# A change to a kernel

A Trainium2 kernel in raw Bass. Each change is traced through the code before it is run; then its result is given, and at the end why.

## The inputs

From the reference program:

~~~python
D_MODEL = 1024
BATCH = 1
SEQ = 256
DEPTH = 1
CHUNK = 64
Q_BLOCK = 128
SB_HEADS = 8
SB_HEAD_DIM = 64
SB_WIDTH = SB_HEADS * SB_HEAD_DIM
RW_HEADS = 8
RW_HEAD_DIM = 64
RW_WIDTH = RW_HEADS * RW_HEAD_DIM
W_LORA = 64
A_LORA = 64
G_LORA = 128
GN_EPS = RW_HEAD_DIM * 1e-5
N_BRANCH = 2
SB_COLS = 3 * SB_WIDTH
RW_COLS = 3 * RW_WIDTH + W_LORA + A_LORA + G_LORA
GATE_COLS = N_BRANCH * D_MODEL
IN_COLS = SB_COLS + RW_COLS + GATE_COLS
D_FF = ((8 * D_MODEL + 3 * 256 - 1) // (3 * 256)) * 256
RMS_EPS = 1e-6
D_MIX = D_MODEL
POOL_WIDTH = D_MIX // 4
POOL_WINDOWS = (2, 4, 8, 16)
N_POOL_GROUPS = len(POOL_WINDOWS)
POOL_GROUP_DIM = POOL_WIDTH // N_POOL_GROUPS
SSD_WIDTH = D_MIX - POOL_WIDTH
SSD_HEAD_DIM = 64
SSD_HEADS = SSD_WIDTH // SSD_HEAD_DIM
SSD_GROUPS = 4
SSD_HEADS_PER_GROUP = SSD_HEADS // SSD_GROUPS
SSD_STATE = 128
SSD_CONV = 4
SSD_CHUNK = 128
SSD_CONV_DIM = SSD_WIDTH + 2 * SSD_GROUPS * SSD_STATE
N_EXPERT_GROUPS = 4
EXPERTS_PER_GROUP = 8
TOP_K = 2
def setup_inputs(seed=0):
    out = dict(first_inputs(seed))
    for name, value in second_inputs(seed + 1).items():
        if name != "x":
            out[name + "_2"] = value
    return out
def setup_inputs(seed=0):
    import zlib
    import numpy as np
    out = dict(_drawn_inputs(seed))
    spreads = {}
    factors = {'lnx_b': 3.911, 'conv_b_2': 3.17, 'b_group_2': 8.0, 'b_router_2': 4.998, 'd_skip_2': 3.068}
    for name, (base, spread) in spreads.items():
        noise = np.random.default_rng([zlib.crc32(name.encode()), seed]).standard_normal(out[name].shape)
        drawn = base * np.exp(spread * noise) if base else spread * noise
        out[name] = __import__('jax').numpy.asarray(drawn.astype(out[name].dtype))
    for name, factor in factors.items():
        out[name] = (out[name] * factor).astype(out[name].dtype)
    return out
~~~

## The kernel

This version passes the check below. Parts that the changes do not touch are left out, as marked.

~~~python
import numpy as np
import concourse.bass as bass
from concourse import mybir
from contextlib import ExitStack
F32 = mybir.dt.float32
F32R = mybir.dt.float32r
U8 = mybir.dt.uint8
I32 = mybir.dt.int32
ALU = mybir.AluOpType
ACT = mybir.ActivationFunctionType
AX = mybir.AxisListType
P = 128
SEQ = 256
NT = SEQ // P
D = 1024
# ... lines 16 to 26 left out
EPS = 1e-6
# ... lines 28 to 39 left out
EF = 512
KE = EF // P
# ... lines 42 to 57 left out
CONST, NCONST = const_layout()
# ... lines 59 to 127 left out
    for mm in RW_ORDER:
# ... lines 129 to 135 left out
    for mm in range(2):
# ... lines 137 to 228 left out
        for name, w, first, last in buffers:
# ... lines 230 to 245 left out
def build(nc, A, out):
    BANK = plan_banks()
    ctx = ExitStack()
    with ctx:
        sems = {}
        def S(name):
            if name not in sems:
                sems[name] = ctx.enter_context(nc.semaphore(name))
            return sems[name]
        start = {}
        def sb(name, shape, dt=F32):
            start[name] = -(-nc.sbuf_base // 32) * 32
            return ctx.enter_context(nc.sbuf_tensor(name, shape, dt))
        def rounded(name, shape, buffer, words=0):
            return nc.alloc_sbuf_tensor_at(name, [P] + shape, F32R, offset=start[buffer] + 4 * words)
        con = sb("con", [P, NCONST])
        lvl = sb("lvl", [P, 2 * LEVELS * P], U8)
        parcol = sb("parcol", [P, PARBLOCK[-1]])
        xres = sb("xres", [P, NT, D])
        hT = sb("hT", [P, KD, SEQ])
        small = sb("small", [P, 616])
# ... lines 267 to 271 left out
        bank = [ctx.enter_context(nc.psum_tensor(f"bank{b}", [P, 512], F32)) for b in range(8)]
# ... lines 273 to 287 left out
        ss, ms, sd, rstd = ([tiny(4) for _ in range(7)] for _ in range(4))
# ... lines 289 to 291 left out
        gss, gms, spare, b_perm, slot_gate = tiny(8), tiny(8), tiny(3), tiny(16), tiny(1)
# ... lines 293 to 303 left out
        g1, g2, wua, gup, npost, fpost, fin = (B(n) for n in ("g1", "g2", "wua", "gup", "npost", "fpost", "fin"))
# ... lines 305 to 318 left out
        hi, hi_rw = ([rounded(f"{b}_high{n}", [SLOT], "arena", where[f"{b}{n}"][0]) for n in range(3)] for b in ("hi", "hrw"))
        fh, fT_lo = (rounded(n, [KF, SEQ], "arena", where[b][0]) for n, b in (("f_high", "fh"), ("f_low", "fT")))
        hT_hi = {n: rounded(f"h{n}_high", [KD, SEQ], "arena", where[f"hh{n}"][0]) for n in (0, 1, 2, 3)}
        hT0_lo, hT3_lo = (rounded(f"h{n}_low", [KD, SEQ], "arena", where[f"hl{n}"][0]) for n in (0, 3))
        osb_hi, osb_lo, orw_hi, orw_lo = (rounded(n, [PAIRS, SEQ], "arena", where[b][0]) for n, b in (
            ("osb_high", "osbh"), ("osb_low", "osb"), ("orw_high", "orwh"), ("orw_low", "orw")))
        hT_lo, ring_lo = rounded("h_low", [KD, SEQ], "hT"), rounded("ring_low", [RING, SLOT], "ring")
        merged_hi = rounded("merged_high", [KD, SEQ], "arena", where["mgh"][0])
        merged_lo = [rounded(f"merged_low{n}", [4, SEQ], "arena", where[f"gates{n}"][0]) for n in range(2)]
# ... lines 328 to 333 left out
        ys, ysq, mixT, gtmp = B("ys", NT), B("ysq", NT), B("mixT", KD), B("gtmp")
        ew = B("ew", 3)
        sa, ac, acT = B("sa", NT), B("ac", NT), B("acT", NT, KE)
        lg, gate, rs = B("lg", NT), B("gate", NT), B("rs")
        posq, gateq, onew, square_out = B("posq"), B("gateq"), B("onew", NT, 2), B("xh")[:, 0:D]
        hg = hT
# ... lines 340 to 346 stand in the diff
            if turn:
                pe.wait_ge(bank_free[b], turn)
            return bank[b]
        def full(key):
            return bank_full[BANK[key][0]], 1
        def filled(eng, key):
            b, turn = BANK[key]
            eng.wait_ge(bank_full[b], turn + 1)
            return bank[b]
# ... lines 356 to 369 left out
        for c, last in enumerate((("qk", 1), ("qk", 3), ("v", 1))):
# ... lines 371 to 379 left out
        stream("sb_out", [(0, cols(A["w_sb_out"][0], 0, D))], ("sem", "sb_used", 1))
# ... lines 381 to 398 left out
        for n, (key, parts, last) in enumerate(W):
# ... lines 400 to 445 left out
        out_tok = out[0].rearrange("(i p) d -> p i d", p=P)
        block = ctx.enter_context(nc.Block())
        @block.sync
        def _(sp):
            sp.dma_start(xres[:, :, :], x_tok).then_inc(S("x_in"), 16)
            def parameters(t):
                a = 0
                for name, r in PAR[t]:
                    src = A[name].rearrange("x y z -> (x y z)") if len(A[name].shape) == 3 else \
                        A[name].rearrange("x y -> (x y)")
                    sp.dma_start(parrow[a:a + r, t, :], src.rearrange("(r c) -> r c", c=P)).then_inc(S(f"par_in{t}"), 16)
                    a += r
            parameters(0)
            sp.dma_start(con[:, 0:P], A["consts"][:, 0:P]).then_inc(S("ident_in"), 16)
            freed_by = {}
            def bcast(dst, src, n):
                return sp.dma_start(dst, src.partition_broadcast(P)).then_inc(S(n), 16)
            for n, (key, parts, last) in enumerate(W):
                r = n % RING
                if n == 2:
                    sp.dma_start(con[:, P:NCONST], A["consts"][:, P:NCONST]).then_inc(S("con_in"), 16)
                    for t in range(1, NPAR):
                        parameters(t)
                if n == 3:
                    sp.dma_start(wua[0:64, :], A["w_up"][0]).then_inc(S("small_in"), 16)
                    sp.dma_start(wua[64:128, :], A["a_up"][0]).then_inc(S("small_in"), 16)
                    sp.dma_start(gup[:, :], A["g_up"][0]).then_inc(S("small_in"), 16)
                    sp.dma_start(B("lvlf"), A["levels"]).then_inc(S("lvl_in"), 16)
# ... lines 474 to 478 left out
                if key == ("ada", 3):
                    bcast(dtb, A["dt_bias_2"][0], "router_in")
                    sp.dma_start(wgr[:, :, 0:EG], A["w_group_2"][0].rearrange("(p k) c -> p k c", p=P)).then_inc(S("router_in"), 16)
                    sp.dma_start(wgr[:, :, EG:36], A["w_router_2"][0].rearrange("(p k) c -> p k c", p=P)).then_inc(S("router_in"), 16)
# ... lines 483 to 488 left out
                for c0, src in parts:
                    k, w = src.shape[1], src.shape[2]
                    dst = ring[:, r, c0:c0 + k * w].rearrange("p (k c) -> p k c", k=k)
                    sp.dma_start(dst, src).then_inc(slot_full[r], 16)
# ... lines 493 to 503 left out
            sp.wait_ge(S("gms"), NT)
            drained(sp, ("pm",))
            for x in (1, 0):
                if x == 0:
                    for r in range(RING):
                        filled(sp, freed_by[r])
                for c in range(KD // 2):
                    load_w13(0, c, x)
                for c in range(KE // 2):
                    load_w2(0, 0, c, x)
            sp.wait_ge(S("xn"), 8)
            for c in range(KE // 2):
                for x in range(2):
                    load_w2(1, 1, c, x)
            def next_w13(p):
                for c in range(KD // 2):
                    sp.wait_ge(S("w13_used"), p * 4 + (c + 1))
                    for x in range(2):
                        load_w13(p + 1, c, x)
            def next_w2(p, q, used):
                for c in range(KE // 2):
                    sp.wait_ge(S("w2_used"), used + (c + 1))
                    for x in range(2):
                        load_w2(p + 2, q, c, x)
            with sp.Fori(0, EP // 2 - 2) as it:
                for q in range(2):
                    next_w13(it * 2 + q)
                    next_w2(it * 2 + q, q, it * 4 + 2 * q)
            next_w13(EP - 4)
            next_w2(EP - 4, 0, 2 * (EP - 4))
            next_w13(EP - 3)
# ... lines 535 to 543 stand in the diff
            ident = K("ident")
            def keep_busy(ps, n):
                for _ in range(n):
                    mm(ps[:, 0:512], ident, con[:, 0:512], start=True, stop=True)
            def norm_transposes(s):
                for kk in range(4):
                    ps = write(pe, ("hT", s, kk))
                    if kk == 0:
                        keep_busy(ps, (0, 7, 10, 4)[s])
                    for k2 in range(2):
                        for i in range(NT):
# ... lines 555 to 557 left out
                            last = nc.tensor.transpose(ps[:, (k2 * NT + i) * P:(k2 * NT + i + 1) * P],
                                                       xn[s][:, i, k * P:(k + 1) * P], ident)
# ... lines 560 to 609 left out
            def to_columns(t):
# ... lines 611 to 613 left out
                nc.tensor.transpose(ps[:, 0:rows], parrow[0:rows, t, :], ident[0:rows, 0:rows]).then_inc(*full(("par", t)))
# ... lines 615 to 740 left out
            for j in range(2):
                gate_ps = write(pe, ("ga", j))
                for h in range(4 * j, 4 * j + 4):
# ... lines 744 to 755 left out
                    mm(ps[:, SEQ:SEQ + P], K("neg_suffix"), rz[:, h, SEQ:SEQ + P], start=False, stop=True,
                       skip_group_check=True).then_inc(*full(("l", h)))
# ... lines 758 to 760 left out
            for p in range(PAIRS):
# ... lines 762 to 765 left out
                for h in range(2):
                    d = DH * h
                    n = 2 * p + h
                    mm(ps[d:d + DH, 0:SEQ], vtok[:, 0, n * DH:(n + 1) * DH], az[:, n, 0:SEQ], start=True, stop=False,
                       skip_group_check=True)
# ... lines 771 to 991 left out
            for g in range(GRP):
                o, c0 = 64 * (g % 2), SEQ * (g // 2)
                mm(ps[o:o + 64, c0:c0 + SEQ], u[:, 0, g * 64:(g + 1) * 64], band[:, g, 0:SEQ], start=(g < 2), stop=False,
                   skip_group_check=True)
# ... lines 996 to 1083 left out
            keep_busy(ps, 5)
# ... lines 1085 to 1092 left out
                uses = max(t for bb, t in BANK.values() if bb == b) + 1
                pe.wait_ge(bank_free[b], uses)
            def clear_sums():
                pe.wait_ge(S("zero"), 1)
# ... lines 1097 to 1102 stand in the diff
                    for i in range(NT):
                        for x in (x_hi, x_lo):
                            last = mm(b[:, (k % 2) * SEQ:(k % 2 + 1) * SEQ], x[:, i, k * P:(k + 1) * P], one[:, i, :],
                                      start=(i == 0 and x is x_hi), stop=(i == NT - 1 and x is x_lo))
                    if k % 2:
                        last.then_inc(S("gathered"), 1)
            def both(b, x):
                return bank[b][x * CAP:(x + 1) * CAP, 0:512]
            def hidden(p, q, quads):
                pe.wait_ge(S("hg"), quads * 4)
                if not isinstance(p, int) or p > 0:
                    pe.wait_ge(S("ac_turned"), p)
                    pe.wait_ge(S("w_turned"), p)
# ... lines 1116 to 1123 left out
            def turn_ac(p):
                pe.wait_ge(S("ac"), p + 1)
                for f in range(KE):
                    last = nc.tensor.transpose(bank[6][:, f * P:(f + 1) * P], ac[:, 0, f * P:(f + 1) * P], ident)
                last.then_inc(S("turns"), 1)
            def turn_weights(q, quads):
                pe.wait_ge(S("onew"), quads)
                for i in range(NT):
                    last = nc.tensor.transpose(bank[7][:, i * P:(i + 1) * P], onew[:, i, q, :], ident)
                last.then_inc(S("w_turns"), 1)
            def expert_out(p, q, turn):
# ... lines 1135 to 1148 stand in the diff
                        for y in (y_hi[n], y_lo[:, n, :]):
                            last = mm(bank[2 * i + n][:, 0:512], oneT[:, i * P:(i + 1) * P], y, start=False, stop=False,
                                      skip_group_check=True)
                    if isinstance(p, int) and p == EP - 1:
                        last.then_inc(S("summed"), 1)
            keep_busy(bank[4], 5)
            pe.wait_ge(S("crowded"), 1)
            many = pe.value_load(crowded[0:1, 0:1])
            with pe.If(many > 0):
                clear_sums()
                with pe.Fori(0, EP // 2) as two:
                    for q in range(2):
# ... lines 1161 to 1163 left out
                        for x in range(2):
                            for i in range(NT):
                                for half in range(2):
                                    for k in range(KD):
                                        last = mm(bank[4 + 2 * i + half][:, 0:512], hT[:, k, i * P:(i + 1) * P],
                                                  w13s[x][:, k, half * EF:(half + 1) * EF], start=(k == 0), stop=(k == KD - 1))
                                    last.then_inc(S("hidden"), 1)
                            for i in range(NT):
                                pe.wait_ge(S("act_out"), it * 4 + (2 * x + i + 1))
                                for f in range(KE):
                                    last = nc.tensor.transpose(bank[4 + 2 * i][:, f * P:(f + 1) * P],
                                                               ac[:, i, f * P:(f + 1) * P], ident)
                                last.then_inc(S("turns"), 1)
                            for c in range(KE // 2):
                                pe.wait_ge(w2_full[q][c], two * 32 + 32)
                            for i in range(NT):
                                pe.wait_ge(S("turned"), it * 4 + (2 * x + i + 1))
                                for n in range(2):
                                    for f in range(KE):
                                        last = mm(bank[2 * i + n][:, 0:512], acT[:, i, f, :],
                                                  w2s[q][x][f // 2][:, f % 2, n * 512:(n + 1) * 512],
                                                  start=False, stop=False, skip_group_check=True)
                                if x == 1:
                                    last.then_inc(*((S("w13_used"), 4) if i == 0 else (S("w2_used"), 2)))
            with pe.Else():
                pe.wait_ge(S("x_split"), NT)
                pe.wait_ge(S("one"), 1)
# ... lines 1191 to 1197 stand in the diff
                with pe.Fori(0, EP // 2 - 1) as it:
                    p = it * 2 + 1
                    hidden(p, 1, it + 1)
                    pe.wait_ge(S("one"), it + 2)
                    pe.wait_ge(S("y_slots"), p * 2)
# ... lines 1203 to 1215 left out
                    expert_out(p, 0, it + 1)
                hidden(EP - 1, 1, EP // 2)
                combine(EP - 2)
# ... lines 1219 to 1224 stand in the diff
            A_ = nc.scalar.activation
            def bcast(dst, src, n):
                return act.dma_start(dst, src.partition_broadcast(P)).then_inc(S(n), 16)
            squares = [0]
            def next_square():
                if squares[0]:
                    act.wait_ge(S("sq"), squares[0])
                squares[0] += 1
            def pre_norm(n, ready, dump):
                for i in range(NT):
                    ready(i)
                    next_square()
                    A_(dump, xres[:, i, :], ACT.Square, accum_out=ss[n][:, i:i + 1]).then_inc(S("sq"), 1)
            def root(n):
                act.wait_ge(S("ms"), n + 1)
                A_(sd[n][:, 0:NT], ms[n][:, 0:NT], ACT.Sqrt).then_inc(S("sd"), 1)
            def load_root(n):
                act.wait_ge(S("sd"), 1)
                A_(spare[:, n:n + 1], sd[0][:, 0:1], ACT.Sqrt)
            def transposed(s, scale, bias):
                for kk in (0, 2):
                    ps = filled(act, ("hT", s, kk))
                    for k2 in range(2):
                        k = 2 * kk + k2
                        kw = {"bias": bias(k)} if bias else {}
                        ins = A_(hT[:, k, :], ps[:, k2 * SEQ:(k2 + 1) * SEQ], ACT.Identity, scale=scale(k), **kw)
                    ins.then_inc(*free(("hT", s, kk)))
            def post_norm(n, name):
                for j in range(4):
# ... lines 1254 to 1256 left out
                    A_(junk[:, 0:512], ps[:, :], ACT.Square, accum_out=ss[n][:, 2 * i + half:2 * i + half + 1]
                       ).then_inc(S("sq"), 1)
                root(n)
            def high_parts(n):
# ... lines 1261 to 1264 left out
                for a in range(2):
                    f = slice(a * words // 2, (a + 1) * words // 2)
                    A_(high_of(n)[:, f], ring[:, r, f], ACT.Copy).then_inc(S("high"), 1)
# ... lines 1268 to 1275 left out
            pre_norm(0, lambda i: act.wait_ge(S("x_in"), 16), junk)
# ... lines 1277 to 1281 left out
            A_(hT_hi[0][:, :, :], hT[:, :, :], ACT.Copy).then_inc(S("h0_high"), 1)
# ... lines 1283 to 1290 left out
            for j in RW_ORDER:
# ... lines 1292 to 1302 left out
                elif j == 3:
# ... lines 1304 to 1310 left out
                    for jj in range(2):
                        ps = filled(act, ("lg", jj))
                        A_(gT[:, 2 * jj:2 * jj + 2, :].rearrange("p a b -> p (a b)"), ps[:, :], ACT.Copy).then_inc(*free(("lg", jj)))
                    act.wait_ge(S("kk_raw"), 1)
                    A_(tmp, kkT, ACT.Square).then_inc(S("kk_sq"), 1)
                elif j == 0:
                    ps = filled(act, ("kn",))
                    A_(nmr[0:HEADS, :], ps[0:HEADS, 0:SEQ], ACT.Sqrt).then_inc(*free(("kn",)))
# ... lines 1319 to 1321 left out
            A_(aT, cum, ACT.Exp, scale=DECAY).then_inc(S("e_inc"), 1)
            A_(lw, lw, ACT.Exp, scale=DECAY).then_inc(S("e_exc"), 1)
            A_(tmp, cum, ACT.Exp, scale=-DECAY).then_inc(S("e_inv"), 1)
            A_(pc, total, ACT.Exp, scale=DECAY).then_inc(S("pc"), 1)
# ... lines 1326 to 1330 left out
            A_(cum, cum, ACT.Exp, scale=DECAY).then_inc(S("e_suf"), 1)
# ... lines 1332 to 1343 left out
            def to_tokens(i):
                ps = filled(act, ("tok", i, 0))
                A_(zb[:, i, :, DH:P], ps[:, :].rearrange("p (h d) -> p h d", h=HEADS), ACT.Copy).then_inc(*free(("tok", i, 0)))
                ps = filled(act, ("tok", i, 1))
                A_(btok[:, i, :], ps[:, :], ACT.Copy).then_inc(*free(("tok", i, 1)))
# ... lines 1349 to 1358 left out
            def ada_rows(c):
# ... lines 1360 to 1363 left out
                A_(dst, src, ACT.Copy).then_inc(*free(("ad", c)))
            for p in range(PAIRS):
# ... lines 1366 to 1368 left out
                A_(osb[:, p, :], ps[:, 0:SEQ], ACT.Copy).then_inc(*free(("o", p)))
            c = 1
            for i in range(NT):
# ... lines 1372 to 1385 left out
                for q in range(2):
# ... lines 1387 to 1389 left out
                    A_(tk[:, 4 * q:4 * q + 4, :], v[:, :, DH:P], ACT.Copy).then_inc(*free(("u", i, q)))
                ps = filled(act, ("y", i))
                A_(yT[:, :, i * P:(i + 1) * P], ps[:, :].rearrange("p (h t) -> p h t", h=4), ACT.Copy).then_inc(*free(("y", i)))
            for j in range(2):
                drained(act, ("m", j))
            A_(tmp, yT, ACT.Square).then_inc(S("y_sq"), 1)
            A_(hT_hi[3][:, :, :], hT[:, :, :], ACT.Copy).then_inc(S("h3_high"), 1)
# ... lines 1397 to 1400 left out
            A_(osb_hi[:, :, :], osb, ACT.Copy).then_inc(S("osb_high"), 1)
# ... lines 1402 to 1404 left out
            A_(nmr[0:HEADS, :], nmr[0:HEADS, :], ACT.Sqrt).then_inc(S("y_sd"), 1)
# ... lines 1406 to 1411 left out
            A_(orw_hi[:, :, :], orw, ACT.Copy).then_inc(S("orw_high"), 1)
# ... lines 1413 to 1415 left out
            for dm in range(KD):
                act.wait_ge(S("merged"), dm + 1)
                A_(merged_hi[:, dm, :], gates[dm], ACT.Copy).then_inc(S("merged_high"), 1)
# ... lines 1419 to 1422 left out
            pre_norm(2, lambda i: act.wait_ge(S("x_new"), i + 1), junk)
# ... lines 1424 to 1428 left out
            for f in range(KF):
# ... lines 1430 to 1433 left out
                if f % 2:
                    drained(act, ("ff", f - 1))
                    drained(act, ("ff", f))
                    A_(fh[:, f - 1:f + 1, :], fT[:, f - 1:f + 1, :], ACT.Copy).then_inc(S("f_high"), 1)
# ... lines 1438 to 1442 left out
            pre_norm(4, lambda i: act.wait_ge(S("x_new"), 2 + i + 1), junk)
# ... lines 1444 to 1478 left out
            A_(dtmp, dtmp, ACT.Exp, scale=-1.0).then_inc(S("dt_e"), 1)
# ... lines 1480 to 1492 left out
            for i in range(NT):
                for a in range(2):
                    ps = filled(act, ("xt", i, a))
                    w = 512 if a == 0 else 256
                    A_(xtok[:, i, 512 * a:512 * a + w], ps[:, 0:w], ACT.Copy).then_inc(*free(("xt", i, a)))
            ps = filled(act, ("bt",))
            A_(btk, ps[:, :], ACT.Copy).then_inc(*free(("bt",)))
            for a in range(2):
                ps = filled(act, ("cst", a))
                A_(st[:, 384 * a:384 * a + 384], ps[:, 0:384], ACT.Copy).then_inc(*free(("cst", a)))
            for i in range(NT):
                act.wait_ge(S("gms"), i + 1)
                A_(gms[:, GRP * i:GRP * i + GRP], gms[:, GRP * i:GRP * i + GRP], ACT.Sqrt).then_inc(S("gsd"), 1)
                for a in range(2):
                    ps = filled(act, ("mt", i, a))
                    for c in range(4 if a == 0 else 2):
                        m = 4 * a + c
                        ins = A_(mixT[:, 2 + m, i * P:(i + 1) * P], ps[:, c * P:(c + 1) * P], ACT.Copy,
                                 scale=par("ssd_norm_w_2", m))
                    ins.then_inc(*free(("mt", i, a)))
            pre_norm(5, lambda i: act.wait_ge(S("x_new"), 4 + i + 1), junk)
            root(5)
            transposed(3, lambda k: modc[:, 32 + k:33 + k], lambda k: modc[:, 24 + k:25 + k])
            for i in range(NT):
                act.wait_ge(S("xn"), 6 + i + 1)
                A_(x_hi[:, i, :], xn[3][:, i, :], ACT.Copy).then_inc(S("x_high"), 1)
# ... lines 1519 to 1525 left out
            with act.If(many > 0):
                with act.Fori(0, EP) as it:
                    for x in range(2):
                        for i in range(NT):
                            act.wait_ge(S("hidden"), it * 8 + (4 * x + 2 * i + 2))
                            A_(sa[:, i, :], bank[4 + 2 * i][:, :], ACT.Silu).then_inc(S("sa"), 1)
                        for i in range(NT):
                            act.wait_ge(S("turns"), it * 4 + (2 * x + i + 1))
                            A_(acT[:, i, :, :], bank[4 + 2 * i][:, :].rearrange("p (f t) -> p f t", f=KE), ACT.Copy
                               ).then_inc(S("turned"), 1)
            with act.Else():
                def gathered(t, half, b):
                    act.wait_ge(S("gathered"), t * 4 + (2 * half + 1))
                    for k2 in range(2):
                        k = 4 * half + k2
                        ins = A_(hg[:, k, :], bank[b][:, k2 * SEQ:(k2 + 1) * SEQ], ACT.Identity, bias=modc[:, 24 + k:25 + k],
                                 scale=modc[:, 32 + k:33 + k])
                    ins.then_inc(S("hg"), 1)
                def silu(p):
                    act.wait_ge(S("w13_used"), p * 4 + 4)
                    A_(sa[:, 0, :], bank[6][:, :], ACT.Silu).then_inc(S("sa"), 1)
                def turned(p):
# ... lines 1548 to 1557 stand in the diff
                    slots_out(p)
                gathered(0, 0, 4)
                gathered(0, 1, 6)
                pair(0)
                with act.Fori(0, EP // 2 - 1) as it:
                    p = it * 2 + 1
                    silu(p)
                    gathered(it + 1, 0, 4)
                    turned(p)
                    gathered(it + 1, 1, 4)
                    slots_out(p)
# ... lines 1569 to 1576 stand in the diff
                _, words = split_words(n)
                pool.wait_ge(S("high"), 2 * n + 2)
                low_part(nc.gpsimd, n, 0, words).then_inc(S("in2_low"), 1)
            pool.wait_ge(S("csil"), 1)
# ... lines 1581 to 1585 left out
            for half in range(2):
                pool.wait_ge(S("att_ln"), half + 1)
                hs = slice(4 * half, 4 * half + 4)
# ... lines 1589 to 1594 left out
            eye = K("ident").unsqueeze(1).to_broadcast([P, HEADS, P])
# ... lines 1596 to 1603 left out
            for c in range(KF // 2):
                pool.wait_ge(S("f_high"), c + 1)
                f = slice(2 * c, 2 * c + 2)
                nc.gpsimd.tensor_tensor(fT_lo[:, f, :], fT[:, f, :], fh[:, f, :].bitcast(F32), ALU.subtract).then_inc(S("f_low"), 1)
# ... lines 1608 to 1610 left out
        def _(dve):
            V = nc.vector
            steps = [0]
            def link(ins):
                steps[0] += 1
                ins.then_inc(S("dve_step"), 1)
                dve.wait_ge(S("dve_step"), steps[0])
            def cast(ap, *shape):
                return ap.to_broadcast(list(shape))
            sq_seen = [0]
            def inverse_root(n, halves):
                sq_seen[0] += NT * halves
                dve.wait_ge(S("sq"), sq_seen[0])
                src = ss[n][:, 0:NT]
                if halves == 2:
                    v = ss[n].rearrange("p (i h) -> p i h", h=2)
                    link(V.tensor_tensor(ms[n][:, 0:NT], v[:, :, 0], v[:, :, 1], ALU.add))
                    src = ms[n][:, 0:NT]
                V.tensor_scalar(ms[n][:, 0:NT], src, 1.0 / D, EPS, ALU.mult, ALU.add).then_inc(S("ms"), 1)
                dve.wait_ge(S("sd"), n + 1)
                link(V.reciprocal(rstd[n][:, 0:NT], sd[n][:, 0:NT]))
            def pre_norm(n, s, spread=False):
                inverse_root(n, 1)
                for i in range(NT):
                    dst, src = xn[s][:, i, :], xres[:, i, :]
                    if spread:
                        dst, src = dst.rearrange("t (k p) -> t k p", k=KD), src.rearrange("t (p k) -> t k p", k=KD)
                    V.tensor_scalar(dst, src, rstd[n][:, i:i + 1], None, ALU.mult).then_inc(S("xn"), 1)
# ... lines 1639 to 1647 left out
            def transposed_low(s, scale, bias):
                for kk in range(4):
# ... lines 1650 to 1653 left out
                    for k2 in range(2):
# ... lines 1655 to 1658 left out
                        else:
                            ins = V.scalar_tensor_tensor(hT_lo[:, k, :], cols, scale(k), hT_hi[s][:, k, :].bitcast(F32), ALU.mult, ALU.subtract)
                    if bias:
                        link(ins)
                        ins = V.tensor_tensor(hT_lo[:, two, :], hT[:, two, :], hT_hi[s][:, two, :].bitcast(F32), ALU.subtract)
# ... lines 1664 to 1670 left out
            def post_norm(n, name, buf, weight):
                for j in range(4):
                    half, i = (j // 2, j % 2) if name == "mo" else (j % 2, j // 2)
                    ps = filled(dve, (name, i, half))
                    dve.wait_ge(S("sq"), sq_seen[0] + j + 1)
# ... lines 1676 to 1679 left out
                for i in range(NT):
                    V.scalar_tensor_tensor(xres[:, i, :], buf[:, i, :], rstd[n][:, i:i + 1], xres[:, i, :], ALU.mult, ALU.add
                                           ).then_inc(S("x_new"), 1)
# ... lines 1683 to 1693 left out
            V.tensor_tensor(hT0_lo[:, :, :], hT[:, :, :], hT_hi[0][:, :, :].bitcast(F32), ALU.subtract).then_inc(S("h0_low"), 1)
# ... lines 1695 to 1701 left out
            for n, j in enumerate(RW_ORDER):
                ps = filled(dve, ("rw", j))
                dve.wait_ge(S("rw_own"), n + 1)
                for h in range(2):
                    m = 2 * j + h
                    dst = shifted(m)[:, 1:SEQ]
                    ins = V.scalar_tensor_tensor(dst, ps[:, h * SEQ:(h + 1) * SEQ - 1], par("mu_rw", m), dst, ALU.mult, ALU.add)
# ... lines 1709 to 1734 left out
                elif j == 0:
                    drained(dve, ("kn",))
                    link(V.tensor_scalar(nmr[0:HEADS, :], nmr[0:HEADS, :], 1e-12, None, ALU.max))
                    V.reciprocal(nmr[0:HEADS, :], nmr[0:HEADS, :]).then_inc(S("kk_inv"), 1)
# ... lines 1739 to 1752 left out
            V.tensor_tensor(lw, cum, lw, ALU.subtract).then_inc(S("ex"), 1)
            for j in (0, 1):
                drained(dve, ("rw", j))
            for m in range(4):
                ins = V.scalar_tensor_tensor(bon[:, m, :], rT[:, m, :], par("r_k", m), kT[:, m, :], ALU.mult, ALU.mult)
# ... lines 1758 to 1767 left out
            V.tensor_tensor(ch, cast(tot.unsqueeze(3), P, 4, 4, CH), ch, ALU.subtract).then_inc(S("to_end"), 1)
# ... lines 1769 to 1813 left out
            for i in range(NT):
                for h in range(HEADS):
                    ps = filled(dve, ("g", i, h))
                    V.tensor_tensor(gm[:, h, :], ps[:, :], K("gram_mask"), ALU.mult).then_inc(*free(("g", i, h)))
# ... lines 1818 to 1847 left out
                for p in range(PAIRS):
                    ins = V.scalar_tensor_tensor(phi[:, k - 1, p, :], K("ident"), pc[:, 4 * p + k:4 * p + k + 1],
# ... lines 1850 to 1860 left out
            for j in range(2):
                ps = filled(dve, ("m", j))
                V.tensor_tensor(yT[:, 2 * j:2 * j + 2, :], yT[:, 2 * j:2 * j + 2, :],
                                ps[:, :].rearrange("p (a b) -> p a b", a=2), ALU.subtract).then_inc(*free(("m", j)))
            dve.wait_ge(S("h3_high"), 1)
            V.tensor_tensor(hT3_lo[:, :, :], hT[:, :, :], hT_hi[3][:, :, :].bitcast(F32), ALU.subtract).then_inc(S("h3_low"), 1)
# ... lines 1867 to 1869 left out
            V.tensor_tensor(osb_lo[:, :, :], osb, osb_hi[:, :, :].bitcast(F32), ALU.subtract).then_inc(S("osb_low"), 1)
# ... lines 1871 to 1873 left out
            V.reciprocal(nmr[0:HEADS, :], nmr[0:HEADS, :]).then_inc(S("y_inv"), 1)
# ... lines 1875 to 1890 left out
            V.tensor_tensor(orw_lo[:, :, :], orw, orw_hi[:, :, :].bitcast(F32), ALU.subtract).then_inc(S("orw_low"), 1)
# ... lines 1892 to 1911 left out
            for i in range(NT):
                dve.wait_ge(S("x_new"), i + 1)
# ... lines 1914 to 1927 left out
            dve.wait_ge(S("x_new"), 4)
# ... lines 1929 to 1931 left out
            for j in range(7):
                drained(dve, ("xb", j))
                for d in range(1, 4):
                    for h in range(2):
                        m = 2 * j + h
                        ins = V.scalar_tensor_tensor(xs[:, m, d:SEQ], xraw[:, m, 0:SEQ - d], par("conv_w_2", (3 - d) * MX + m),
# ... lines 1938 to 1993 left out
            def gated_norm(i):
# ... lines 1995 to 1998 left out
                V.tensor_scalar(gms[:, g], gss[:, g], 1.0 / GW, EPS, ALU.mult, ALU.add).then_inc(S("gms"), 1)
# ... lines 2000 to 2017 left out
            for i in range(NT):
                for n in range(2):
                    f = slice(512 * n, 512 * n + 512)
                    ps = filled(dve, ("mx", i, n))
                    V.tensor_tensor(gtmp, ps[:, :], g1[:, f], ALU.mult).then_inc(*free(("mx", i, n)))
                    drained(dve, ("mx", i, n))
                    ins = V.tensor_tensor(xres[:, i, f], xres[:, i, f], gtmp, ALU.add)
                    if n == 1:
                        ins.then_inc(S("x_new"), 1)
                        dve.wait_ge(S("x_new"), 5 + i)
                    else:
                        link(ins)
            dve.wait_ge(S("x_new"), 6)
# ... lines 2031 to 2033 left out
            V.memset(rs[0:1, 0:1], 0.0).then_inc(S("zero"), 1)
            for kk in range(4):
                drained(dve, ("hT", 3, kk))
            for i in range(NT):
                dve.wait_ge(S("x_high"), i + 1)
                V.tensor_tensor(x_lo[:, i, :], xn[3][:, i, :], x_hi[:, i, :].bitcast(F32), ALU.subtract).then_inc(S("x_split"), 1)
# ... lines 2040 to 2057 left out
            V.tensor_tensor(ex_g, lg[:, :, 0:EG], cast(best_g.unsqueeze(2), P, NT, EG), ALU.subtract).then_inc(S("g_shift"), 1)
# ... lines 2059 to 2068 left out
            V.tensor_tensor(rtb[1][:, 0:NT], v2, v1, ALU.subtract).then_inc(S("v_gap"), 1)
# ... lines 2070 to 2085 left out
            for i in range(NT):
                link(V.tensor_copy(by_pair(gateq)[:, i], pairs(gate)[:, i]))
            ps = filled(dve, ("rk",))
            ranks = ps[:, 0:NT * EXPERTS].rearrange("p (i c) -> p i c", i=NT)
            for i in range(NT):
                link(V.scalar_tensor_tensor(by_pair(posq)[:, i], pairs(ranks)[:, i], 1.0, pairs(sel)[:, i], ALU.add, ALU.mult))
# ... lines 2092 to 2097 left out
            def in_rows(x):
                return x.rearrange("s (q f) -> s q f", f=KE)
            def by_row(x):
                return x.rearrange("s (f q) -> s q f", f=KE)
            with dve.If(many > 0):
                with dve.Fori(0, EP) as it:
                    for x in range(2):
                        for i in range(NT):
                            dve.wait_ge(S("sa"), it * 4 + (2 * x + i + 1))
# ... lines 2107 to 2113 stand in the diff
                    return buf[:, bass.ds(t * 8, 8)].unsqueeze(2).to_broadcast([P, 4 * NT, CAP])
                def by_slot(x):
                    return x.rearrange("p (y s) -> p y s", s=CAP)
                one_flat = by_slot(one[:, :, :].rearrange("p i c -> p (i c)"))
# ... lines 2118 to 2128 left out
                def gathered(t, half, b):
                    dve.wait_ge(S("gathered"), t * 4 + (2 * half + 2))
                    for k2 in range(2):
                        k = 4 * half + 2 + k2
                        ins = V.tensor_scalar(hg[:, k, :], bank[b][:, k2 * SEQ:(k2 + 1) * SEQ], modc[:, 32 + k:33 + k],
                                              modc[:, 24 + k:25 + k], ALU.mult, ALU.add)
                    ins.then_inc(S("hg"), 1)
                def activate(p):
                    dve.wait_ge(S("sa"), p + 1)
                    V.tensor_tensor(by_row(ac[:, 0, :]), in_rows(sa[:, 0, :]), in_rows(bank[7][:, :]), ALU.mult).then_inc(S("ac"), 1)
                def weights_turned(p):
                    dve.wait_ge(S("w_turns"), p + 1)
                    V.tensor_reduce(slot_gate, bank[7][:, 0:SEQ], AX.X, ALU.add)
# ... lines 2142 to 2150 stand in the diff
                    slots_out(p)
                choose(0)
                gathered(0, 0, 5)
                gathered(0, 1, 7)
# ... lines 2155 to 2168 left out
                gathered(EP // 2 - 1, 1, 5)
                weights_turned(EP - 3)
                weigh(EP // 2 - 1)
# ... lines 2172 to 2193 stand in the diff
        'conv_b_2', 'dt_bias_2', 'a_log_2', 'd_skip_2', 'ssd_norm_w_2', 'w_out_2', 'w_group_2', 'b_group_2',
        'w_router_2', 'b_router_2', 'w13_2', 'w2_2', 'final_norm_w_2']
def kernel(**inputs):
# ... lines 2197 to 2210 left out
    out = nc.dram_tensor("out", (1, SEQ, D), _mybir.dt.from_np(_np.dtype("float32")), kind="ExternalOutput").ap()
# ... lines 2212 to 2214 left out
~~~

## The check

Each version is built for the chip and then run in the instruction-level simulator with its race detector on. The run must end, and the outputs must be finite and agree with the reference within bounds. A version can fail by a data race, a semaphore race, a deadlock, NaN or inf, wrong values, a read of memory that it has not written, or a refusal by the build. The simulator fills memory that was never written with NaN and refuses most reads of bytes that still belong to an earlier tile.

## Change 1, to the kernel above

~~~diff
--- before.py
+++ after.py
@@ -340,7 +340,9 @@
         one, oneT = rounded("one_r", [NT, 2 * P], "arena", where["one"][0]), rounded("one_turned", [SEQ], "arena", where["oneT"][0])
         x_hi, x_lo = (rounded(n, [NT, D], "arena", where[b][0]) for n, b in (("x_high", "xh"), ("x_low", "xn3")))
         y_hi = [rounded(f"y_high{n}", [512], "arena", where[b][0] + EF)[:, :] for n, b in enumerate(("sa", "ac"))]
-        y_lo = rounded("y_low", [2, 512], "con", CONST["gram_mask"][0])
+        a = CONST["gram_mask"][0]
+        y_out = con[:, a:a + D].rearrange("p (n c) -> p n c", n=2)
+        y_lo = rounded("y_low", [2, 512], "con", a)
         rtb = [B("rt", 8)[:, n] for n in range(8)]
         def write(pe, key):
             b, turn = BANK[key]
@@ -535,9 +537,11 @@
             next_w13(EP - 2)
             next_w2(EP - 3, 1, 2 * (EP - 3))
             for i in range(NT):
-                sp.wait_ge(S("y_out"), i + 1)
-                sp.dma_start(out_tok[:, i, :], xres[:, i, :]).then_inc(S("stored"), 16)
-            sp.wait_ge(S("stored"), 16 * NT)
+                for n in range(2):
+                    if (i, n) != (1, 1):
+                        sp.wait_ge(S("y_out"), 2 * i + n + 1)
+                        sp.dma_start(out_tok[:, i, n * 512:(n + 1) * 512], xres[:, i, n * 512:(n + 1) * 512]).then_inc(S("stored"), 16)
+            sp.wait_ge(S("stored"), 16 * 2 * NT)
         @block.tensor
         def _(pe):
             mm = nc.tensor.matmul
@@ -1097,6 +1101,12 @@
                 for b in range(4):
                     mm(bank[b][:, 0:512], rs[0:1, 0:1].to_broadcast([1, P]), gtmp[0:1, 0:512], start=True, stop=False,
                        skip_group_check=True)
+            def residual_sums():
+                pe.wait_ge(S("x_new"), 6)
+                for i in range(NT):
+                    for n in range(2):
+                        mm(bank[2 * i + n][:, 0:512], ident, xres[:, i, n * 512:(n + 1) * 512], start=True, stop=False,
+                           skip_group_check=True)
             def gather(half, b0):
                 for k in range(4 * half, 4 * half + 4):
                     b = bank[b0 + (k % 4) // 2]
@@ -1135,14 +1145,16 @@
                 pe.wait_ge(S("ac_turned"), p + 1)
                 for c in range(KE // 2):
                     pe.wait_ge(w2_full[q][c], turn * 32 + 32)
-                    for f in (2 * c, 2 * c + 1):
-                        for n in range(2):
+                    for n in range(2):
+                        for f in (2 * c, 2 * c + 1):
                             for x in range(2):
                                 last = mm(both(4 + n, x), acT[:, 0, f, x * CAP:(x + 1) * CAP],
                                           w2s[q][x][f // 2][:, f % 2, n * 512:(n + 1) * 512], start=(f == 0), stop=(f == KE - 1))
+                        if c == KE // 2 - 1 and n == 0:
+                            last.then_inc(S("y_first"), 1)
                     last.then_inc(S("w2_used"), 1)
             def combine(p):
-                pe.wait_ge(S("y_slots"), p * 2 + 2)
+                pe.wait_ge(S("y_low"), p * 2 + 2)
                 pe.wait_ge(S("w_turned"), p + 1)
                 for i in range(NT):
                     for n in range(2):
@@ -1191,7 +1203,7 @@
                 gather(0, 4)
                 gather(1, 6)
                 hidden(0, 0, 1)
-                clear_sums()
+                residual_sums()
                 turn_ac(0)
                 turn_weights(0, 1)
                 expert_out(0, 0, 0)
@@ -1219,6 +1231,7 @@
                 turn_ac(EP - 1)
                 turn_weights(1, EP // 2)
                 expert_out(EP - 1, 1, EP // 2 - 1)
+                keep_busy(bank[6], 3)
                 combine(EP - 1)
         @block.scalar
         def _(act):
@@ -1548,10 +1561,9 @@
                     act.wait_ge(S("turns"), p + 1)
                     A_(acT[:, 0, :, :], bank[6][:, :].rearrange("p (f t) -> p f t", f=KE), ACT.Copy).then_inc(S("ac_turned"), 1)
                 def slots_out(p):
-                    act.wait_ge(S("w_turned"), p + 1)
-                    act.wait_ge(S("w2_used"), p * 2 + 2)
                     for n in range(2):
-                        A_(y_hi[n], bank[4 + n][:, :], ACT.Copy, scale=slot_gate[:, 0:1]).then_inc(S("y_high"), 1)
+                        act.wait_ge(S("y_slots"), p * 2 + (n + 1))
+                        A_(y_hi[n], y_out[:, n, :], ACT.Copy).then_inc(S("y_high"), 1)
                 def pair(p):
                     silu(p)
                     turned(p)
@@ -1569,8 +1581,16 @@
                     pair(it * 2 + 2)
                 pair(EP - 1)
             load_root(2)
-            pre_norm(6, lambda i: act.wait_ge(S("x_new"), 6 + i + 1), square_out)
-            root(6)
+            for i in range(NT):
+                act.wait_ge(S("summed"), i + 1)
+                for n in range(2):
+                    next_square()
+                    A_(square_out[:, 0:512], bank[2 * i + n][:, :], ACT.Square, accum_out=ss[6][:, 2 * i + n:2 * i + n + 1]
+                       ).then_inc(S("sq"), 1)
+                act.wait_ge(S("ms"), 6 + i + 1)
+                A_(sd[6][:, i:i + 1], ms[6][:, i:i + 1], ACT.Sqrt).then_inc(S("sd"), 1)
+            act.wait_ge(S("y_out"), 2 * NT)
+            act.dma_start(out_tok[:, 1, 512:D], xres[:, 1, 512:D]).then_inc(S("stored"), 16)
         @block.gpsimd
         def _(pool):
             def whole_low(n):
@@ -2107,7 +2127,16 @@
                             V.scalar_tensor_tensor(by_row(ac[:, i, :]), in_rows(sa[:, i, :]), gate[:, i, bass.ds(it * 2 + x, 1)],
                                                    in_rows(bank[5 + 2 * i][:, :]), ALU.mult, ALU.mult).then_inc(S("act_out"), 1)
                 dve.wait_ge(S("w2_used"), 2 * EP)
-                V.memset(rs[0:1, 0:1], 0.0).then_inc(S("summed"), NT)
+                for i in range(NT):
+                    for n in range(2):
+                        f = slice(512 * n, 512 * n + 512)
+                        link(V.tensor_tensor(gtmp, bank[2 * i + n][:, :], g2[:, f], ALU.mult))
+                        ins = V.tensor_tensor(bank[2 * i + n][:, :], xres[:, i, f], gtmp, ALU.add)
+                        if n == 0:
+                            link(ins)
+                        else:
+                            ins.then_inc(S("summed"), 1)
+                            dve.wait_ge(S("summed"), i + 1)
             with dve.Else():
                 slot = K("slot").unsqueeze(1).to_broadcast([P, 4 * NT, CAP])
                 def of_quad(buf, t):
@@ -2142,9 +2171,15 @@
                     V.tensor_scalar(oneT[:, :], bank[7][:, 0:SEQ], 0.0, None, ALU.is_gt).then_inc(S("w_turned"), 1)
                 def slots_out(p):
                     for n in range(2):
+                        if n == 0:
+                            dve.wait_ge(S("y_first"), p + 1)
+                        else:
+                            dve.wait_ge(S("w2_used"), p * 2 + 2)
+                        V.scalar_tensor_tensor(y_out[:, n, :], bank[4 + n][:, :], slot_gate[:, 0:1], g2[:, n * 512:(n + 1) * 512],
+                                               ALU.mult, ALU.mult).then_inc(S("y_slots"), 1)
+                    for n in range(2):
                         dve.wait_ge(S("y_high"), p * 2 + (n + 1))
-                        V.scalar_tensor_tensor(y_lo[:, n, :], bank[4 + n][:, :], slot_gate[:, 0:1], y_hi[n].bitcast(F32), ALU.mult,
-                                               ALU.subtract).then_inc(S("y_slots"), 1)
+                        V.tensor_tensor(y_lo[:, n, :], y_out[:, n, :], y_hi[n].bitcast(F32), ALU.subtract).then_inc(S("y_low"), 1)
                 def pair(p):
                     activate(p)
                     weights_turned(p)
@@ -2172,22 +2207,18 @@
                 slots_out(EP - 3)
                 pair(EP - 2)
                 pair(EP - 1)
-            for i in range(NT):
-                dve.wait_ge(S("summed"), i + 1)
+            dve.wait_ge(S("fin_in"), 16)
+            for i in range(NT):
+                sq_seen[0] += 2
+                dve.wait_ge(S("sq"), sq_seen[0])
+                link(V.tensor_tensor(ms[6][:, i:i + 1], ss[6][:, 2 * i:2 * i + 1], ss[6][:, 2 * i + 1:2 * i + 2], ALU.add))
+                V.tensor_scalar(ms[6][:, i:i + 1], ms[6][:, i:i + 1], 1.0 / D, EPS, ALU.mult, ALU.add).then_inc(S("ms"), 1)
+                dve.wait_ge(S("sd"), 6 + i + 1)
+                link(V.reciprocal(rstd[6][:, i:i + 1], sd[6][:, i:i + 1]))
                 for n in range(2):
                     f = slice(512 * n, 512 * n + 512)
-                    link(V.tensor_tensor(gtmp, bank[2 * i + n][:, :], g2[:, f], ALU.mult))
-                    ins = V.tensor_tensor(xres[:, i, f], xres[:, i, f], gtmp, ALU.add)
-                    if n == 1:
-                        ins.then_inc(S("x_new"), 1)
-                        dve.wait_ge(S("x_new"), 7 + i)
-                    else:
-                        link(ins)
-            dve.wait_ge(S("x_new"), 8)
-            inverse_root(6, 1)
-            dve.wait_ge(S("fin_in"), 16)
-            for i in range(NT):
-                V.scalar_tensor_tensor(xres[:, i, :], xres[:, i, :], rstd[6][:, i:i + 1], fin, ALU.mult, ALU.mult).then_inc(S("y_out"), 1)
+                    V.scalar_tensor_tensor(xres[:, i, f], bank[2 * i + n][:, :], rstd[6][:, i:i + 1], fin[:, f], ALU.mult, ALU.mult
+                                           ).then_inc(S("y_out"), 1)
 _INS = ['x', 'norm_mix_pre', 'w_in', 'b_gate', 'mu_rw', 'w0', 'w_up', 'a0', 'a_up', 'g_up', 'k_k', 'k_a', 'r_k',
         'lnx_w', 'lnx_b', 'w_sb_out', 'w_rw_out', 'w_o', 'norm_mix_post', 'norm_ffn_pre', 'w_ffn_gate', 'w_ffn_up',
         'w_ffn_down', 'norm_ffn_post', 'c_2', 'w_ada_2', 'b_ada_2', 'w_in_2', 'w_pool_2', 'pool_scale_2', 'conv_w_2',
~~~

### Trace

1. The hunks in order.
- Names: `y_out`, an F32 view of `con[:, a:a+D]`, covers the same words as `y_lo`.
- SP: output goes in half rows, three stores on `y_out`; ACT issues the fourth; `stored` target is 64.
- PE: `residual_sums` seeds banks 0–3 from `ident` and `xres`, replacing `clear_sums` in Else.
- PE `expert_out`: n is outside f, with a new semaphore `y_first`. `combine` waits `y_low`.
- PE tail: `keep_busy(bank[6], 3)`.
- ACT `slots_out`: waits `y_slots`, copies `y_out`; its waits on `w_turned` and `w2_used` go.
- ACT tail: squares read banks 0–3, with a root per token tile.
- DVE If: scales the sums by `g2` and adds `xres` in PSUM.
- DVE `slots_out`: first writes `y_out` with `slot_gate` and `g2`, then `y_lo`.
- DVE tail: per-tile norm from PSUM into `xres`.

2. Do the stores count up? `y_out` receives four increments, in order (0,0),(0,1),(1,0),(1,1). SP waits 1, 2, 3 and skips (1,1). ACT waits `2 * NT` = 4, then stores the last half. Four DMAs of 16 give 64 = `16 * 2 * NT`. Nothing waits for an intermediate value of `stored`, so the count holds.

3. Is the residual seed ordered and kept? `pe.wait_ge(S("x_new"), 6)` comes after all four `gtmp` additions into `xres`. Each of banks 0–3 gets one full 512-column `start=True`, and combines use `start=False`, so bits are set and additions accumulate, as the Trainium skill describes for the written bits. Operands are F32 in SBUF. `xres` is next written in the final loop, after `sq`, which follows `summed`, which PE raises after these matmuls. Closed.

4. Does `y_first` mean bank 4 is complete? With KE = 4, c = 0 does n=0 f=0,1 and n=1 f=0,1. At c = 1, n=0 does f=2,3 and then increments `y_first`; n=1 follows and raises `w2_used`. Matmuls complete in program order. For p = 0 DVE waits 1, and 2 for bank 5; a middle p = 7 waits 8 and 16; p = EP-1 waits EP and 2·EP. While DVE reads bank 4, PE writes bank 5, a different bank. The values agree.

5. Are the in-place slots safe? ACT reads `y_out[:, n]` after `y_slots` p·2+n+1. DVE writes `y_lo` on the same words only after `y_high` p·2+n+1. The next p's `y_out` write waits `y_first` p+1, raised by `expert_out(p)`, which stands behind `combine(p-1)` in the PE queue. That wait also covers the `y_hi` rewrite through `y_slots`. The write-after-read cases close.

6. Who orders `slot_gate` now? The writer is DVE: `V.tensor_reduce(slot_gate, bank[7][:, 0:SEQ], AX.X, ALU.add)`, with no increment. The next line is `V.tensor_scalar(oneT[:, :], ...).then_inc(S("w_turned"), 1)`. The old first reader was ACT, after `act.wait_ge(S("w_turned"), p + 1)`; the old DVE reader waited for ACT's `y_high`, so it inherited that order. Both routes have gone: ACT no longer waits `w_turned`, and the DVE reader now stands ahead of `y_high`.

7. Does the new wait bring the order by another route? The first new reader waits `y_first` p+1, raised in `expert_out(p)`. Its printed body begins with `pe.wait_ge(S("ac_turned"), p + 1)` and then `w2_full`. `ac_turned` comes from ACT's copy, which waits `turns`, raised after `ac`; `activate(p)` raises `ac` before `weights_turned(p)` runs. `hidden(p)` waits `w_turned` only to p, the previous expert pair. `combine(p)` waits `w_turned` p+1, but follows `expert_out(p)` on PE. For p = EP-1 the PE tail is `turn_ac`, `turn_weights`, `expert_out`, `keep_busy`, `combine`: `y_first` = EP needs `w_turned` only to EP-1. No semaphore path leads through `y_first` from reduce(p) to the read.

8. Is there a DVE self-wait between them? The line numbers leave `pair(p)` as `activate(p)`, `weights_turned(p)`, `slots_out(p)` with nothing between. The tail calls `pair(EP - 2)` and `pair(EP - 1)`. So the DVE stream is reduce → tensor_scalar → wait `y_first` → `scalar_tensor_tensor` with `slot_gate[:, 0:1]`. No `link` and no wait on `w_turned` stands there. The Trainium skill says that the drain does not make a same-engine read-after-write safe, and names exactly a `[P,1]` reduce result used as the next op's scalar. It also measured that one intervening op removes the stale value, and `oneT` is one such op, so the value itself probably arrives. That is a timing observation; the semaphore order is missing, and the surrounding code closes such pairs with `link`, as in `link(V.reciprocal(rstd[6]...))` before its scalar use.

9. Does `keep_busy(bank[6], 3)` collide? ACT's last read of bank 6 ends before `ac_turned` EP, which `expert_out(EP-1)` awaited, so the bank is free. The moving operand `con[:, 0:512]` would meet DVE's write of `y_out` only if `CONST["gram_mask"][0]` were below 512. `const_layout` is left out, so this stays undecided.

10. Tail counts. Six earlier roots leave `ms` and `sd` at 6; the new waits are 7 and 8 on each. `sq_seen` rises by 2 per tile, matching two squares. `ss[6]` has four columns, all used. For i=0 ACT has finished banks 0,1 before DVE reads them and moves on to 2,3. In If, DVE raises `summed` per tile after writing both banks, and its PSUM writes are fp32 with SBUF inputs. `square_out` overlays `x_hi`, whose PE readers precede `summed`. All close.

11. Weighing. Stores, seed, `y_first`, slot reuse and tail are consistent. The remaining fault is the unordered write and read of `slot_gate` on DVE in every `pair`, left by the removed `w_turned` wait; the possible `con` overlap would fall in the same class. Values are expected to be right, so a wrong result would not show before the detector. The forecast is a data race on `slot_gate`, the main doubt being whether the detector demands a semaphore across one intervening DVE instruction.

Verdict before the run: it fails with a data race (chance of passing: 23 in 100).

### Result

The version failed with a data race.

~~~text
RaceCondition: Single-core race (core 0)
READ(small) without proper synchronization with prior op WRITE(small) which is DVE instruction #508, but this READ is only synchronized with DVE instructions through #507.
Prior Instruction I-7593 : DVE TensorReduce wait:S[w_turns]>=1 out=[dt.float32@small_set+609:[[616, 128], [1, 1]]] in=[dt.float32@bank7_set:[[512, 128], [1, 256]]] op=AluOpType.add axis=AxisListType.X 
Current Instruction I-7596 : DVE TensorScalarPtr wait:S[y_first]>=1 out=[dt.float32@con_set+640:[[2728, 128], [1, 512]]] in=[dt.float32@bank4_set:[[512, 128], [1, 512]], dt.float32@small_set+609:[[616, 128], [1, 1]], dt.float32@arena_set+27648:[[32864, 128], [1, 512]]] op0=AluOpType.mult reverse0=False op1=AluOpType.mult reverse1=False apply_transpose=False is_tensor_scalar_addr=False is_scalar_tensor_tensor=True is_tensor_tensor_scan=False negate_second_output=False  update:S[y_slots]++1
~~~

## Trying a fix

Steps 6 to 8 found this fault. DVE #508 is the `TensorReduce` that writes `small_set+609`, `slot_gate`; `I-7596` reads it behind `y_first` alone, synchronized through #507. The DVE reader itself needs `w_turned` at `p + 1`, whose increment follows the reduce.

~~~diff
--- before.py
+++ after.py
@@ -2173,4 +2173,5 @@
                     for n in range(2):
                         if n == 0:
+                            dve.wait_ge(S("w_turned"), p + 1)
                             dve.wait_ge(S("y_first"), p + 1)
                         else:
~~~

The `oneT` instruction after the reduce raises `w_turned`, so its count `p + 1` covers #508 for both gate reads. DVE issues that increment before the wait in every `slots_out(p)`, so no deadlock arises. The message puts `y_out` at `con_set+640`, beyond the 512 columns of `keep_busy`. What remains is a fault this race hid, such as the earlier reads of `g2`, whose writers are left out, or the rewritten tail; both look ordered. Chance of passing: 86 in 100.

The patched version deadlocked.

~~~text
DeadlockException: Deadlock detected!
simulate(): machine quiescent with 15 timeline(s) still parked — deadlock:
  Core 0: DVE waits for an instruction of its own.
  The program has branches, so an instruction said to be still to come may never run.
  Core 0: DVE is stuck at I-7757 (TensorScalarPtr, kernel.py:2216): dve_step (Sem247) is 84 and must be >= 90. DVE I-7
~~~

### A second try, on top of the first

The run got past the `slot_gate` race, so the first cause and patch held; the change has a second fault that the race hid. `link` raises `steps[0]` while the kernel is built and `dve_step` only when the instruction runs. In the `many > 0` branch the change calls it for `gtmp` at n = 0 and 1 and for `ins` at n = 0: three calls per tile, six in all. The run likely took Else, where none of these executed. At the first link of the tail `dve_step` is 84, and the wait, held by the next `TensorScalarPtr`, wants 84 + 6 = 90. The message is cut after that. A repair must order these six pairs without `link`. `y_low` serves: printed code uses it only in Else, and no new semaphore is needed.

~~~diff
--- before.py
+++ after.py
@@ -2131,8 +2131,10 @@
                     for n in range(2):
                         f = slice(512 * n, 512 * n + 512)
-                        link(V.tensor_tensor(gtmp, bank[2 * i + n][:, :], g2[:, f], ALU.mult))
+                        V.tensor_tensor(gtmp, bank[2 * i + n][:, :], g2[:, f], ALU.mult).then_inc(S("y_low"), 1)
+                        dve.wait_ge(S("y_low"), 3 * i + 2 * n + 1)
                         ins = V.tensor_tensor(bank[2 * i + n][:, :], xres[:, i, f], gtmp, ALU.add)
                         if n == 0:
-                            link(ins)
+                            ins.then_inc(S("y_low"), 1)
+                            dve.wait_ge(S("y_low"), 3 * i + 2)
                         else:
                             ins.then_inc(S("summed"), 1)
~~~

The tail's first link now waits for 84, the value reached in Else. In the `many > 0` branch `y_low` counts 1, 2, 3 for the first tile and 4, 5, 6 for the second, each wait behind its own increment, and `summed` still closes each tile. The shortage of six matches exactly. What remains is a fault in the rest of the tail, where the `sq`, `ms`, `sd`, `y_out` and `stored` counts agree on recount. Chance of passing: 90 in 100.

The patched version passed the check.

The run confirms that neither message returns and that the Else path ends within bounds; the patched version was not run on a chip. The `y_low` waits in the `many > 0` branch were not exercised, since I-7596 shows that Else ran. The first patch adds a missing order and the second mends a wait count; neither gives up any part of the change. The second try's "must" was too strict: keeping `link` and adding six matching increments to `dve_step` in Else would also even the count. The first try's claim about every `slots_out(p)` rests, for the middle trips, on left-out lines of the DVE loop. The `w_turned` wait could also end `weights_turned(p)`. The first try's "both look ordered" was false of the tail, whose first `link` hung.

## Why change 1 failed

The rule comes from the message and from the Trainium skill's VectorE page: same-engine order does not make a read-after-write safe. Before the change ACT's `w_turned` wait and the DVE's `y_high` wait protected the read. That page also measured that one intervening DVE op removes the stale read of a `[P,1]` reduce result; `oneT` intervenes, so on that measurement only the checker objects to the first fault.

The second fault is a count, and it stops the Else path whatever the timing. A wait value counted while the kernel is built must count only increments that the path taken executes.

The trace in hindsight. The forecast was right. Steps 6 to 8 decided it, by following `y_first` back to `ac`.

Step 10, "All close", is false, and so is step 11's claim that the tail is consistent. Step 10 counted `ms`, `sd` and `sq` but not `dve_step`, which the `link` calls added in the If branch put out of step for the code after it. The race hid this; the first try's run showed it as a deadlock, and the patched version removes it.

Step 9's doubt is settled: the first message's `con_set+640` puts `y_out` at words 640 to 1663, clear of `con[:, 0:512]`.

Step 5's order for middle trips rested on left-out lines.

To carry over. When a change moves the first reader of an unsignalled result to another place or drops a wait, follow the new wait back to see that its path starts after the write. When counted helper waits such as `link` are added inside one runtime branch, recount what the code after the branch waits for.
